# A change to a kernel

A Trainium2 kernel in raw Bass. Each change is traced through the code before it is run; then its result is given, and at the end why.

## The inputs

From the reference program:

~~~python
D_MODEL = 1024
BATCH = 1
SEQ = 256
DEPTH = 2
NSA_HEADS = 8
NSA_KV_GROUPS = 2
NSA_HPG = NSA_HEADS // NSA_KV_GROUPS
NSA_HEAD_DIM = 64
NSA_WIDTH = NSA_HEADS * NSA_HEAD_DIM
NSA_KV_WIDTH = NSA_KV_GROUPS * NSA_HEAD_DIM
NSA_N_KV = 6
CMP_BLOCK = 32
CMP_STRIDE = 16
SEL_BLOCK = 64
SEL_TOP_N = 16
WINDOW = 512
NSA_QBLOCK = 64
POOL_WINDOWS = (2, 4, 8, 16)
POOL_GROUPS = len(POOL_WINDOWS)
POOL_WIDTH = D_MODEL - NSA_WIDTH
POOL_GROUP_DIM = POOL_WIDTH // POOL_GROUPS
A_IN = NSA_WIDTH + NSA_N_KV * NSA_KV_WIDTH + 3 * NSA_HEADS + POOL_WIDTH
GLA_HEADS = 4
GLA_KEY_WIDTH = D_MODEL // 2
GLA_VAL_WIDTH = D_MODEL
GLA_DK = GLA_KEY_WIDTH // GLA_HEADS
GLA_DV = GLA_VAL_WIDTH // GLA_HEADS
GLA_GATE_RANK = 16
GLA_TAU = 16.0
GLA_CHUNK = 64
C_IN = 2 * GLA_KEY_WIDTH + 2 * GLA_VAL_WIDTH + GLA_GATE_RANK
D_FF = 4 * D_MODEL
N_EVEN = (DEPTH + 1) // 2
N_ODD = DEPTH // 2
ALPHA = (2 * DEPTH) ** 0.25
BETA = (8 * DEPTH) ** -0.25
LN_EPS = 1e-5
MASK_VALUE = -1e30
DEPTH_2 = 1
def setup_inputs(seed=0):
    out = dict(first_inputs(seed))
    for name, value in second_inputs(seed + 1).items():
        if name != "x":
            out[name + "_2"] = value
    return out
def setup_inputs(seed=0):
    import zlib
    import numpy as np
    out = dict(_drawn_inputs(seed))
    spreads = {}
    factors = {'a_cmp_pos': 8.0,
     'a_cmp_b1': 21.903,
     'c_gate_b': 5.487,
     'dn_norm_g_2': 2.846,
     'sgu_ln_g_2': 6.026,
     'sgu_ln_b_2': 37.303,
     'spatial_b_2': 2.9,
     'router_group_b_2': 6.204,
     'router_expert_b_2': 32.968,
     'ln2_b_2': 2.858}
    for name, (base, spread) in spreads.items():
        noise = np.random.default_rng([zlib.crc32(name.encode()), seed]).standard_normal(out[name].shape)
        drawn = base * np.exp(spread * noise) if base else spread * noise
        out[name] = __import__('jax').numpy.asarray(drawn.astype(out[name].dtype))
    for name, factor in factors.items():
        out[name] = (out[name] * factor).astype(out[name].dtype)
    return out
~~~

## The kernel

This version passes the check below. Parts that the changes do not touch are left out, as marked.

~~~python
from contextlib import ExitStack
import concourse.bass as bass
from concourse import mybir
ALU = mybir.AluOpType
ACT = mybir.ActivationFunctionType
AX = mybir.AxisListType
F32 = mybir.dt.float32
BF16 = mybir.dt.bfloat16
F32R = mybir.dt.float32r
P = 128
T = 256
TT = T // P
# ... lines 13 to 18 left out
PARTS = 3
CH = 64
# ... lines 21 to 27 left out
NEXP = 16
GROUPS = 4
PER_GROUP = NEXP // GROUPS
SLOT_TILES = GROUPS + 1
VECTORS = 16 * 14
# ... lines 33 to 38 stand in the diff
    with ExitStack() as ctx:
        def sb(name, shape, dt=F32):
            return ctx.enter_context(nc.sbuf_tensor(name, shape, dt))
        sems = {}
        def S(name):
            if name not in sems:
                sems[name] = ctx.enter_context(nc.semaphore(name))
            return sems[name]
        PS = ctx.enter_context(nc.psum_tensor("PS", [P, 8, BANK], F32))
        ring = sb("ring", [P, RING, PIECE])
        w_hi = sb("w_hi", [P, PARTS, PIECE], F32R)
        w_lo = sb("w_lo", [P, PARTS, PIECE], F32R)
# ... lines 51 to 54 left out
        o_lo = sb("o_lo", [P, KT, T], F32R)
        res = sb("res", [P, TT, D])
        gb = sb("gb", [P, 2, D])
        ident = sb("ident", [P, P])
        identb = sb("identb", [P, P], BF16)
# ... lines 60 to 67 stand in the diff
        vec = sb("vec", [P, P])
        cw = sb("cw", [P, P])
        w2c = sb("w2c", [CH, 2, 64])
        posc = cw[:, 96:P].rearrange("p (v k) -> p v k", v=2)
        NARROW = {"wga": (0, 24), "wsm": (192, 16), "wsm2": (320, 16)}
        NARROW_PARTS = (slice(0, 320), slice(320, 448))
# ... lines 74 to 89 left out
        st = sb("st", [P, 96])
        cst = sb("cst", [P, 4])
        s_ab = sb("s_ab", [P, TT, 16])
        s_sc = sb("s_sc", [P, 8, TT, 8])
# ... lines 94 to 100 stand in the diff
            pass
        expert = sb("expert", [P, 13584], F32R)
        def carve(off, *dims, p=P):
            n = 1
            for d in dims:
                n *= d
            v = AR[0:p, off:off + n]
            if len(dims) == 1:
                return v
            names = "abcd"[:len(dims)]
            kw = {names[i]: dims[i] for i in range(len(dims) - 1)}
            return v.rearrange(f"p ({' '.join(names)}) -> p {' '.join(names)}", **kw)
# ... lines 113 to 158 left out
        c_k2T, c_k2 = carve(8192, TT, 4, CH), carve(9216, 4, P)
# ... lines 160 to 165 left out
        s_q, s_k, s_v = carve(0, 4, T), carve(1024, 4, T), carve(2048, 4, T)
        s_o, s_on = s_q, s_k
        s_Bl, s_M = carve(1024, TT, 4, P), carve(2048, 8, P)
        s_WT = s_Bl
        s_z = res[:].rearrange("p t (k n) -> p (t k) n", n=T)
        DB = 3072
        s_D, s_DT, s_qd, s_Kb, s_Ti, s_R, s_Kd, s_Vb = (carve(DB + i * 1024, TT, 4, P) for i in range(8))
# ... lines 173 to 178 stand in the diff
        s_rn = carve(DB + 6156, 4 * BANK)
        s_gd = gb[:].rearrange("p t (k n) -> p (t k) n", n=T)
        s_gs = carve(11276, 8, T)
        s_y = carve(0, 8, T)
        u_u, u_v = carve(DB, TT, D), carve(13324, TT, D)
        u_w, u_wT = carve(DB + 2048, 8, P), carve(DB + 3072, 8, P)
# ... lines 185 to 249 left out
        for hb in range(2):
# ... lines 251 to 293 left out
        before = []
# ... lines 295 to 314 left out
        pieces_for = {}
# ... lines 316 to 323 left out
        def close(ins, name, chunk=None):
            bank, n = use[name]
            ins.then_inc(S(f"full{bank}"), 1)
# ... lines 327 to 330 left out
        def full(eng, name):
            bank, n = use[name]
            eng.wait_ge(S(f"full{bank}"), n + 1)
            return PS[:, bank, :]
        def evacuated(ins, name):
            ins.then_inc(S(f"evac{use[name][0]}"), 1)
# ... lines 337 to 339 left out
        turn = [0]
# ... lines 341 to 345 left out
        def _(pe):
# ... lines 347 to 582 left out
            def advance(steps, n=None):
                for i, _ in enumerate(steps):
                    if i + 1 == n:
                        return
# ... lines 587 to 1080 left out
            def head_transposes(what, hb, t, src):
                ps = claim(pe, (what, hb, t), nxt(0, 6))
                for h in range(4):
                    ins = nc.tensor.transpose(ps[:, h * P:(h + 1) * P], src[:, h, t * P:(t + 1) * P], ident[:])
                close(ins, (what, hb, t))
# ... lines 1086 to 1090 left out
            for hb in range(2):
                if hb == 0:
# ... lines 1093 to 1103 left out
                    pe.wait_ge(S("dn_gates"), 1)
                    ps = claim(pe, "gc", nxt())
                    for t in range(TT):
                        mm(ps[:, t * 8:t * 8 + 8], trif[:], s_sc[:, 1, t, :], start=True, stop=True)
# ... lines 1108 to 1128 left out
                if hb == 0:
                    fill = in_turn([(pair, "z", i, (6, 7)) for i in (0, 2)] + [(token_pair, "gd", i, (6, 7)) for i in (0, 2)])
                else:
                    fill = in_turn([(token_pair, "gs", i, (6, 7)) for i in (0, 2)] + [(token_pair, "uv", 6, (6, 7))])
                advance(fill, 6)
                for j in (2, 3):
                    norm_sums("qn", hb, j, 4, "qk_squares", qn_banks[j])
                turn[0] += 6
                advance(fill, 20)
                pe.wait_ge(S("qk_normed"), 4 * hb + 4)
                for what, rhs in (("kk", s_k), ("kq", s_q)):
                    for t in range(TT):
                        head_products(what, hb, t, rhs)
                for t in range(TT):
                    head_transposes("kt", hb, t, s_k)
                advance(fill, 6)
                for t in range(TT):
# ... lines 1146 to 1166 stand in the diff
                    for t in range(TT):
                        read_out(pe, ("Yl", hb, l, t))
                        read_out(pe, ("Rt", hb, l, t))
                        if l < LEVELS - 1:
                            ps = claim(pe, ("Tl", hb, l, t), nxt(0, 6))
                            for h in range(4):
                                ins = mm(ps[:, h * P:(h + 1) * P], s_R[:, t, h, :], s_Y[:, t, h, :], start=True, stop=True)
                            close(ins, ("Tl", hb, l, t))
                        else:
                            ps = claim(pe, ("Rl", hb, l, t), nxt(0, 6))
# ... lines 1177 to 1188 stand in the diff
                    read_out(pe, ("Rl", hb, LEVELS - 1, t))
                    ps = claim(pe, ("U", hb, t), nxt(0, 6))
                    for h in range(4):
                        ins = mm(ps[:, h * P:(h + 1) * P], s_R[:, t, h, :], s_Vb[:, t, h, :], start=True, stop=True)
                    close(ins, ("U", hb, t))
                ps = claim(pe, ("W", hb), nxt(0, 6))
                for h in range(4):
                    ins = mm(ps[:, h * P:(h + 1) * P], s_Kb[:, 1, h, :], s_R[:, 1, h, :], start=True, stop=True)
                close(ins, ("W", hb))
                advance(fill, 4)
# ... lines 1199 to 1202 left out
                for h in range(4):
                    ins = mm(ps[:, h * P:(h + 1) * P], s_Kd[:, 0, h, :], s_U[:, 0, h, :], start=True, stop=True)
# ... lines 1205 to 1209 left out
                advance(fill, 4)
# ... lines 1211 to 1216 left out
                advance(fill, 4)
# ... lines 1218 to 1224 left out
                advance(fill)
# ... lines 1226 to 1348 left out
        def _(ve):
            v = nc.vector
            steps = [0]
            def after(ins):
                steps[0] += 1
                ins.then_inc(S("vec_step"), 1)
                ve.wait_ge(S("vec_step"), steps[0])
            pieces = [0]
            def split_ahead(n, ahead=PARTS - 1):
                while pieces[0] < min(n + ahead, len(split)):
                    m = pieces[0]
                    pieces[0] += 1
                    ve.wait_ge(S("hi_split"), m + 1)
                    v.tensor_tensor(w_lo[:, m % PARTS], ring_at(index[split[m]]), w_hi[:, m % PARTS].bitcast(F32), ALU.subtract)\
                        .then_inc(S("pieces_split"), 1)
            def bank(name, ahead=PARTS - 1):
                split_ahead(pieces_for[name], ahead)
                return full(ve, name)
            def read(name, ahead=PARTS - 1):
                split_ahead(pieces_for[name], ahead)
                read_out(ve, name)
            def flat(ap):
                return ap.rearrange("p a b -> p (a b)")
            def split_operand(src, k):
                h, lo = flat(o_hi[:, k:k + 2]), flat(o_lo[:, k:k + 2])
                after(v.tensor_copy(h, src))
                v.tensor_tensor(lo, src, h.bitcast(F32), ALU.subtract).then_inc(S("o_split"), 1)
# ... lines 1376 to 1388 left out
            def normalize(t):
                ve.wait_ge(S("deviation"), n_norm[0] * TT + t + 1)
                after(v.reciprocal(st[:, 16 * t + 15:16 * t + 16], st[:, 16 * t + 14:16 * t + 15]))
                for n in range(2):
                    r = res[:, t, n * BANK:(n + 1) * BANK]
                    v.tensor_scalar(r, r, st[:, 16 * t + 12:16 * t + 13], st[:, 16 * t + 15:16 * t + 16], ALU.subtract, ALU.mult).then_inc(S("normed"), 1)
            def low_half(l, t, b):
# ... lines 1396 to 1401 left out
                v.tensor_tensor(x_lo[:, ks, ts], n_v[:, ks, ts], x_hi[:, ks, ts].bitcast(F32), ALU.subtract).then_inc(S("x_split"), 1)
# ... lines 1403 to 1412 left out
            def last_norm(l, alpha):
# ... lines 1414 to 1416 left out
                def centred(t):
                    ve.wait_ge(S("variance"), n_norm[0] * TT + t + 1)
                    for n in range(2):
                        r = half(res, t, n)
                        v.scalar_tensor_tensor(r, r, st[:, 16 * t + 12:16 * t + 13], half(gb, 0, n), ALU.subtract, ALU.mult).then_inc(S("centred"), 1)
# ... lines 1422 to 1501 left out
            def narrow_low(n):
                c = NARROW_PARTS[n]
                ve.wait_ge(S("narrow_hi"), n + 1)
                v.tensor_tensor(n_lo[:, c], narrow[:, c], n_hi[:, c].bitcast(F32), ALU.subtract).then_inc(S("narrow_split"), 1)
# ... lines 1506 to 1528 left out
            v.tensor_tensor(sc, sc, over_c(cmx), ALU.subtract).then_inc(S("c_shifted"), 1)
# ... lines 1530 to 1548 left out
            def weigh(n):
# ... lines 1550 to 1557 left out
                v.tensor_tensor(s, s, w.unsqueeze(2).broadcast_to([P, nh, nk]), ALU.mult).then_inc(S("probs"), 1)
# ... lines 1559 to 1577 left out
            def feed_forward(l, ln):
                for c in range(NFF):
# ... lines 1580 to 1596 left out
                    v.tensor_tensor(lo, h, hi.bitcast(F32), ALU.subtract).then_inc(S("hidden"), 1)
# ... lines 1598 to 1606 left out
            v.tensor_reduce(w_rc[:, 1], w_rt[:].rearrange("p k n -> p n k"), AX.X, ALU.add).then_inc(S("router_sums"), 1)
# ... lines 1608 to 1626 left out
            def to_end(c):
                o = c % 2 * CH + CH - 1
                return c_eb[:, c // 2, :, o:o + 1].broadcast_to([P, 4, CH])
            for t in range(TT):
                v.tensor_tensor(c_k2T[:, t], c_k[:, :, t * P:t * P + CH], to_end(2 * t), ALU.mult).then_inc(S("k_to_end"), 1)
            v.tensor_tensor(c_k3[:, :, CH:P], c_k[:, :, CH:P], to_end(1), ALU.mult)
            v.tensor_copy(c_q3[:, :, 0:CH], c_q[:, :, P:P + CH])
            v.tensor_tensor(c_q3[:, :, CH:P], c_q[:, :, P + CH:T], to_end(2), ALU.mult)
            ve.wait_ge(S("k_to_end"), 1)
            v.tensor_tensor(c_k3[:, :, 0:CH], c_k2T[:, 0], to_end(1), ALU.mult).then_inc(S("gla_scaled"), 1)
            for t in range(TT):
                ps = bank(("gatt", t)).rearrange("p (h c) -> p h c", h=4)
                evacuated(v.tensor_tensor(c_at[:, t], ps, tri[:].unsqueeze(1).broadcast_to([P, 4, P]), ALU.mult), ("gatt", t))
            ps = bank("goff")
            for t in range(TT):
                read(("gatt", t))
            evacuated(v.tensor_copy(c_at[0:CH].rearrange("p t h c -> p (t h) c")[:, :, CH:P], ps[0:CH].rearrange("p (h c) -> p h c", c=CH)), "goff")
# ... lines 1644 to 1646 left out
            split_ahead(pieces_for[("gr", 1)], PARTS)
            for h in range(4):
# ... lines 1649 to 1654 left out
                else:
                    read(("gr", h))
# ... lines 1657 to 1662 left out
            beta, g_, gcum, glast, f_kd, e_g, f_kb, y_ = (s_sc[:, i] for i in range(8))
# ... lines 1664 to 1668 left out
            read("ab", 0)
            v.tensor_tensor(y_, s_ab[:, :, 0:8], adt[:, 1:2].broadcast_to([P, TT, 8]), ALU.add).then_inc(S("ab_ready"), 1)
            split_ahead(pieces_for["ab"], 1)
            ve.wait_ge(S("ab_act"), 1)
            ve.wait_ge(S("ab_ready"), 1)
            v.tensor_scalar(beta, beta, 1.0, None, ALU.add)
# ... lines 1675 to 1680 stand in the diff
                                    g_[:, t, 4 * hb:4 * hb + 4].unsqueeze(2).broadcast_to([P, 4, P]), ALU.mult).then_inc(S("gate_rows"), 1)
            def gated(hb):
                split_ahead(pieces_for[("dn", hb, 0)], 1)
                ve.wait_ge(S("z_gate"), 4)
                read(("ot", hb, TT - 1))
# ... lines 1686 to 1693 left out
                for j in range(2):
                    k = 4 * hb + 2 * j
                    ve.wait_ge(S("dn_hi"), 2 * hb + j + 1)
                    v.tensor_tensor(flat(o_lo[:, k:k + 2]), flat(s_on[:, 2 * j:2 * j + 2]), flat(o_hi[:, k:k + 2]).bitcast(F32), ALU.subtract)\
                        .then_inc(S("o_split"), 1)
            ve.wait_ge(S("dn_gates"), 1)
            gate_rows(0)
            split_ahead(pieces_for["gc"], 1)
            ps = bank("gc", 0)
            evacuated(v.tensor_copy(s_sc[:, 2:4].rearrange("p a t h -> p (a t h)"), ps[:, 0:32]), "gc")
            read("gc", 0)
            v.tensor_tensor(f_kd, glast, gcum, ALU.subtract).then_inc(S("gate_diff"), 1)
            for hb in range(2):
                hs = slice(4 * hb, 4 * hb + 4)
# ... lines 1708 to 1711 left out
                if hb == 0:
                    ve.wait_ge(S("gate_exp"), 1)
                    v.tensor_tensor(f_kb, e_g, beta, ALU.mult)
                def convolve(n):
                    name = ("qkv"[n // 2], 2 * hb + n % 2)
                    read(name)
                    ve.wait_ge(S("raw_pad"), hb + 1)
                    if n >= 2:
                        ve.wait_ge(S("qkv_done"), 6 * hb + n - 1)
                    first = (n // 2) * 8 + 4 * hb + 2 * (n % 2)
                    for tap in range(3, -1, -1):
                        for m in range(2):
# ... lines 1724 to 1727 left out
                            else:
                                ins = v.scalar_tensor_tensor(o, x, wt, o, ALU.mult, ALU.add)
                        if tap:
                            after(ins)
                    ins.then_inc(S("convolved"), 1)
                for n in range(6):
                    convolve(n)
                    if (hb, n) == (0, 0):
                        split_ahead(pieces_for["gc"], 2)
                def per_head(ap, t):
                    return ap[:, t, hs].unsqueeze(2).broadcast_to([P, 4, P])
# ... lines 1739 to 1743 left out
                ve.wait_ge(S("qk_normed"), 4 * hb + 4)
                ve.wait_ge(S("decay_exp"), hb * TT + TT)
                v.tensor_tensor(s_qd[:, 1], s_qd[:, 1], s_q[:, :, P:T], ALU.mult).then_inc(S("q_decayed"), 1)
                for t in range(TT):
# ... lines 1748 to 1790 stand in the diff
                ps = bank(("vn", hb), 0)
                evacuated(v.tensor_tensor(flat(s_vn[:]), flat(s_U[:, 1]), ps, ALU.subtract), ("vn", hb))
                split_ahead(pieces_for[("ot", hb, TT - 1)], 1)
            gated(1)
            split_ahead(pieces_for[("uv", 0)], PARTS)
# ... lines 1796 to 1801 left out
            split_ahead(pieces_for[("uv", 1)], PARTS)
            for t in range(TT):
# ... lines 1804 to 1806 left out
                after(v.scalar_tensor_tensor(u_v[:, t, :], u_v[:, t, :], st[:, 16 * t + 12:16 * t + 13], res[:, 0, :], ALU.subtract, ALU.mult))
                v.scalar_tensor_tensor(u_v[:, t, :], u_v[:, t, :], st[:, 16 * t + 15:16 * t + 16], res[:, 1, :], ALU.mult, ALU.add)\
                    .then_inc(S("sgu_v"), 1)
            n_norm[0] += 1
            split_ahead(pieces_for[("uv", 2)], PARTS)
# ... lines 1812 to 1817 left out
            for t in range(TT):
                for j in range(2):
                    for i in range(2):
                        read(("uv", 2 * j + i))
                    ps = bank(("sp", t, j))
                    for g in range(4):
                        u = u_u[:, t, (4 * j + g) * P:(4 * j + g + 1) * P]
                        ins = v.scalar_tensor_tensor(u, ps[:, g * P:(g + 1) * P], col("sp_b", 4 * j + g), u, ALU.add, ALU.mult)
# ... lines 1826 to 1828 left out
            for j in range(4):
                ve.wait_ge(S("gated_hi"), j + 1)
                ps = bank(("gT", j))
                evacuated(v.tensor_tensor(flat(x_lo[:, 2 * j:2 * j + 2]), ps, flat(x_hi[:, 2 * j:2 * j + 2]).bitcast(F32), ALU.subtract), ("gT", j))
            for i in range(4):
# ... lines 1834 to 1838 left out
                v.tensor_tensor(y, y, sg, ALU.add).then_inc(S("y_rows"), 1)
# ... lines 1840 to 1865 left out
            def low_rows(t):
                ve.wait_ge(S("r_hi"), t + 1)
                v.tensor_tensor(r_lo[t], xt[:, t], r_hi[t].bitcast(F32), ALU.subtract).then_inc(S("r_split"), 1)
# ... lines 1869 to 1925 left out
            def low_half(h):
# ... lines 1927 to 1930 left out
                v.tensor_tensor(lo, r, w.bitcast(F32), ALU.subtract).then_inc(S("pieces_split" if h else "first_low"), 1)
# ... lines 1932 to 1942 left out
            v.tensor_tensor(sm(12, 1), sm(10, 1), sm(6, 1), ALU.subtract).then_inc(S("router_arg"), 1)
# ... lines 1944 to 1953 left out
            v.tensor_tensor(e_cl[:, :, 1], sm(8), e_cl[:, :, 0].bitcast(F32), ALU.subtract).then_inc(S("combined"), 1)
# ... lines 1955 to 1999 left out
        def _(act):
            a = nc.scalar.activation
            steps = [0]
            def after(ins):
                steps[0] += 1
                ins.then_inc(S("act_step"), 1)
                act.wait_ge(S("act_step"), steps[0])
            pieces = [0]
            def split_ahead(n, ahead=PARTS - 1):
                while pieces[0] < min(n + ahead, len(split)):
                    m = pieces[0]
                    pieces[0] += 1
                    arrived(act, split[m])
                    if m >= PARTS:
                        sem, value = release[split[m - PARTS]]
                        act.wait_ge(S(sem), value)
                    a(w_hi[:, m % PARTS], ring_at(index[split[m]]), ACT.Copy).then_inc(S("hi_split"), 1)
            def bank(name, ahead=PARTS - 1):
                split_ahead(pieces_for[name], ahead)
                return full(act, name)
            def read(name):
                split_ahead(pieces_for[name])
                read_out(act, name)
# ... lines 2023 to 2037 left out
            def direct_half(l, t, b, ahead=0):
                affine_half(l, t, b, x_hi, ahead).then_inc(S("x_hi_direct"), 1)
            def plain_half(l, t, b):
                evacuated(affine_half(l, t, b, n_v), (f"nT{l}", t, b, 0))
            def layer_norm(l, last=False):
# ... lines 2043 to 2045 left out
                if not last:
# ... lines 2047 to 2050 left out
                    a(x_hi[:, 4:8, 0:P], n_v[:, 4:8, 0:P], ACT.Copy).then_inc(S("x_hi"), 1)
# ... lines 2052 to 2060 left out
            for h in range(2):
                for j in (2 * h, 2 * h + 1):
                    ps = full(act, ("xT", j))
                    a(flat(x_hi[:, 2 * j:2 * j + 2]), ps, ACT.Copy).then_inc(S("x0_hi"), 1)
            half = slice(PIECE // 2, PIECE)
            arrived(act, split[0])
            a(w_hi[:, 0, half], ring[:, 0, half], ACT.Copy).then_inc(S("hi_split"), 1)
# ... lines 2068 to 2079 left out
            a(n_hi[:, NARROW_PARTS[0]], narrow[:, NARROW_PARTS[0]], ACT.Copy).then_inc(S("narrow_hi"), 1)
# ... lines 2081 to 2100 left out
            a(n_hi[:, NARROW_PARTS[1]], narrow[:, NARROW_PARTS[1]], ACT.Copy).then_inc(S("narrow_hi"), 1)
# ... lines 2102 to 2126 left out
            for t in range(TT):
                ps = bank(("o", t)).rearrange("p (i q) -> p i q", i=4)
                a(o_hi[:, 0:4, t * P:(t + 1) * P], ps, ACT.Copy).then_inc(S("attn_hi"), 1)
# ... lines 2130 to 2136 left out
            def feed_forward(l, ln):
# ... lines 2138 to 2142 left out
                for c in range(2, NFF):
                    for m in range(2):
# ... lines 2145 to 2147 left out
                        a(f_h[:, c % 4, m * T:(m + 1) * T], ps[:, T:], ACT.Copy).then_inc(S("low_part"), 1)
# ... lines 2149 to 2193 left out
            beta, g_, gcum, glast, f_kd, e_g, f_kb, y_ = (s_sc[:, i] for i in range(8))
# ... lines 2195 to 2211 left out
            def silu(hb, n):
                act.wait_ge(S("convolved"), 6 * hb + n + 1)
                dst = (s_q, s_k, s_v)[n // 2]
                a(flat(dst[:, 2 * (n % 2):2 * (n % 2) + 2]), flat(s_acc[:, n % 2]), ACT.Silu).then_inc(S("qkv_done"), 1)
# ... lines 2216 to 2228 left out
            def delta_norm(hb):
# ... lines 2230 to 2234 left out
                for j in range(2):
                    k = 4 * hb + 2 * j
                    act.wait_ge(S("dn_gated"), 4 * hb + 2 + j + 1)
                    a(flat(o_hi[:, k:k + 2]), flat(s_on[:, 2 * j:2 * j + 2]), ACT.Copy).then_inc(S("dn_hi"), 1)
# ... lines 2239 to 2245 left out
            a(beta, s_ab[:, :, 8:16], ACT.Exp, scale=-1.0)
            after(ins)
            a(f_kb, f_kb, ACT.Ln, bias=1.0).then_inc(S("ab_act"), 1)
# ... lines 2249 to 2251 left out
            split_ahead(pieces_for["gc"], 2)
            act.wait_ge(S("gate_diff"), 1)
            a(e_g, gcum, ACT.Exp)
            a(f_kd, f_kd, ACT.Exp).then_inc(S("gate_exp"), 1)
            for hb in range(2):
                if hb:
                    delta_norm(0)
                for t in range(TT):
                    ps = bank(("GB", hb, t), 1)
                    for h in range(4):
                        ins = a(s_D[:, t, h], ps[:, h * P:(h + 1) * P], ACT.Abs, scale=-1.0, bias=gcum[:, t, 4 * hb + h:4 * hb + h + 1])
# ... lines 2263 to 2267 left out
                for t in range(TT):
# ... lines 2269 to 2272 left out
                    a(flat(s_D[:, t]), flat(s_D[:, t]), ACT.Exp, scale=-1.0).then_inc(S("decay_exp"), 1)
# ... lines 2274 to 2281 left out
                act.wait_ge(S("qkv_done"), 6 * hb + 2)
# ... lines 2283 to 2287 left out
                act.wait_ge(S("qkv_done"), 6 * hb + 4)
                for n in range(2):
                    squares("qn", hb, 2 + n, s_k[:, 2 * n:2 * n + 2], "qk_squares")
                raw(hb, 5)
# ... lines 2292 to 2304 stand in the diff
                        copy(("Rt", hb, l, t), flat(s_R[:, t]))
                    keep_filled(("Yl", hb, l, TT - 1))
                for t in range(TT):
                    copy(("U", hb, t), flat(s_U[:, t]))
                copy(("W", hb), flat(s_WT[:, 1]))
                keep_filled(("W", hb))
                if hb == 0:
                    for i in range(4):
                        read(("z", i))
# ... lines 2314 to 2323 left out
            split_ahead(pieces_for[("uv", 0)], PARTS)
            for i in range(4):
                read(("uv", 4 + i))
# ... lines 2327 to 2331 left out
            split_ahead(pieces_for[("uv", 1)], PARTS)
# ... lines 2333 to 2336 left out
            for i in range(4):
                read(("gd", i))
                g = flat(s_gd[:, 2 * i:2 * i + 2])
                a(g, g, ACT.Sigmoid).then_inc(S("gd_gate"), 1)
            split_ahead(pieces_for[("uv", 2)], PARTS)
            for i in range(4):
                read(("gs", i))
# ... lines 2344 to 2349 left out
            for j in range(4):
                ps = bank(("gT", j))
                a(flat(x_hi[:, 2 * j:2 * j + 2]), ps, ACT.Copy).then_inc(S("gated_hi"), 1)
            for j in range(4):
                ps = bank(("yT", j)).rearrange("p (k t) -> p k t", k=4)
                a(o_hi[:, 4 * (j // 2):4 * (j // 2) + 4, j % 2 * P:(j % 2 + 1) * P], ps, ACT.Copy).then_inc(S("y_hi"), 1)
# ... lines 2356 to 2358 left out
            def rounded_r(t):
                act.wait_ge(S("xt_ready"), 4 * TT + t + 1)
                a(r_hi[t], xt[:, t], ACT.Copy).then_inc(S("r_hi"), 1)
# ... lines 2362 to 2377 left out
            def rounded_half(chunk, h):
                w, r = (x.rearrange("p (u k n) -> p u k n", u=2, n=W)[:, :, 2 * h:2 * h + 2]
                        for x in (w_hi[:, part[chunk] % PARTS], ring_at(index[chunk])))
                a(w, r, ACT.Copy).then_inc(S("hi_split" if h else "first_high"), 1)
# ... lines 2382 to 2391 left out
            sem, value = release[split[part[("gu", 1)] - PARTS]]
# ... lines 2393 to 2404 left out
            def hidden_high(e):
                for s in tiles_of(e):
                    ps = bank(("hT", e, s))[:, 0:T].rearrange("p (k n) -> p k n", k=2)
                    c = slice(parity(e, s) * P, parity(e, s) * P + P)
                    a(e_hi[:, :, c], ps, ACT.Copy).then_inc(S("expert_hi"), 1)
            def rows_high(e):
                for s in tiles_of(e):
                    for half in range(2):
                        ps = bank(("y", s, half))
                        a(e_y[s][0][:, half * BANK:(half + 1) * BANK], ps, ACT.Copy).then_inc(S("expert_rows"), 1)
            def rest_high(ks):
                for k in ks:
                    evacuated(a(xs_hi[:, k], bank(("xsh", k), 1)[:, 0:3 * P], ACT.Copy), ("xsh", k))
            def placement_out(j):
                ps = bank(("PT", j))
                n = min(2, SLOT_TILES - 2 * j)
                evacuated(a(flat(e_PT[:, 2 * j:2 * j + n]), ps[:, 0:n * T], ACT.Copy), ("PT", j))
# ... lines 2422 to 2434 left out
            a(e_hi, ps, ACT.Copy).then_inc(S("expert_hi"), 1)
# ... lines 2436 to 2438 left out
        def _(pool):
            gp = nc.gpsimd
            steps = [0]
            def after(ins):
                steps[0] += 1
                ins.then_inc(S("pool_step"), 1)
                pool.wait_ge(S("pool_step"), steps[0])
# ... lines 2446 to 2448 left out
            def load_affine(n, rows=gb):
                for i in range(2):
                    gp.dma_start(rows[:, i, :], AFF[n][i].unsqueeze(0).broadcast_to([P, D])).then_inc(S("affine"), 16)
            def keep(ap, pattern, base, mult, fill=0.0):
                after(gp.affine_select(out=ap, in_=ap, compare_op=ALU.is_ge, fill=fill, base=base, pattern=pattern, channel_multiplier=mult))
            def grid(ap, b):
                return ap.rearrange("p (k b) -> p k b", b=b)
            after(gp.memset(ident[:], 1.0))
# ... lines 2457 to 2473 stand in the diff
            gp.iota(slot_no[:].bitcast(mybir.dt.int32), pattern=[[1, SLOT_TILES * P]], base=1, channel_multiplier=0)
            after(gp.memset(onesb[:], 1.0))
            gp.tensor_copy(slot_no[:], slot_no[:].bitcast(mybir.dt.int32))
            gp.tensor_scalar(cma[:], cmk[:], -1.0, -NEG, ALU.add, ALU.mult).then_inc(S("consts"), 1)
            for g in range(4):
                gp.memset(a_rc[:, g, 16:T], 1.0 / (2 << g))
            after(gp.tensor_copy(a_rc[:, 0, 0:16], a_ci.bitcast(mybir.dt.int32)))
            for g in range(3, -1, -1):
                ins = gp.tensor_scalar(a_rc[:, g, 0:16], a_rc[:, 0, 0:16], float(2 << g), None, ALU.min)
# ... lines 2483 to 2497 stand in the diff
            pool.wait_ge(S("vec_consts"), 1)
            for j in range(2):
                read_out(pool, ("au", j))
            E = 16 + T
            after(gp.tensor_tensor(ub[:, :, 1:E], ua[:, :, 1:E], ua[:, :, 0:E - 1], ALU.add))
            after(gp.tensor_tensor(uc[:, 1:4, 3:E], ub[:, 1:4, 3:E], ub[:, 1:4, 1:E - 2], ALU.add))
            after(gp.tensor_tensor(ub[:, 2:4, 7:E], uc[:, 2:4, 7:E], uc[:, 2:4, 3:E - 4], ALU.add))
            after(gp.tensor_tensor(uc[:, 3:4, 15:E], ub[:, 3:4, 15:E], ub[:, 3:4, 7:E - 8], ALU.add))
            for g, src in enumerate((ub, uc, ub, uc)):
                ins = gp.tensor_tensor(a_r[:, g], src[:, g, 16:E], a_rc[:, g], ALU.mult)
            after(ins)
            gp.tensor_tensor(a_r, a_r, ua[:, :, 16:E], ALU.subtract).then_inc(S("pooled"), 1)
            def affine(n, l):
                for t in range(TT):
# ... lines 2512 to 2515 left out
                    after(gp.tensor_tensor(xt[:, t, :], res[:, t, :], gb[:, 0, :], ALU.mult))
                    gp.tensor_tensor(xt[:, t, :], xt[:, t, :], gb[:, 1, :], ALU.add).then_inc(S("xt_ready"), 1)
# ... lines 2518 to 2523 left out
            gp.dma_start(gw2[0:16, :], A["c_gate_w2"][0]).then_inc(S("gate_w"), 16)
            gp.dma_start(gw2[16:17, :], A["c_gate_b"]).then_inc(S("gate_w"), 16)
# ... lines 2526 to 2528 left out
            affine(3, 3)
            def bmask(ap):
                return ap.unsqueeze(1).broadcast_to([P, 4, P])
            for hb in range(2):
# ... lines 2533 to 2543 stand in the diff
            pool.wait_ge(S("sp_w"), 16)
            gp.affine_select(out=u_w, in_=u_w, compare_op=ALU.is_ge, fill=0.0, base=0, pattern=[[0, 8], [-1, P]],
                             channel_multiplier=1).then_inc(S("sp_w_masked"), 1)
            read_out(pool, ("yd", 3))
# ... lines 2548 to 2552 left out
        def _(sp):
# ... lines 2554 to 2573 left out
            def load_small():
# ... lines 2575 to 2585 left out
                load(brt[:, 0:4], A["router_group_b_2"].broadcast_to([P, 4]))
                load(brt[:, 4:20], A["router_expert_b_2"].broadcast_to([P, 16]))
                load(adt[:, 0], A["a_log_2"].broadcast_to([P, 8]))
# ... lines 2589 to 2602 left out
            for n, (name, parts) in enumerate(chunks):
                if n == RING:
                    load_vectors()
                if n >= RING:
# ... lines 2607 to 2609 left out
                    else:
                        sp.wait_ge(S(f"full{cmp_used[0]}"), cmp_used[1] + 1)
# ... lines 2612 to 2657 left out
~~~

## The check

Each version is built for the chip and then run in the instruction-level simulator with its race detector on. The run must end, and the outputs must be finite and agree with the reference within bounds. A version can fail by a data race, a semaphore race, a deadlock, NaN or inf, wrong values, a read of memory that it has not written, or a refusal by the build. The simulator fills memory that was never written with NaN and refuses most reads of bytes that still belong to an earlier tile.

## Change 1, to the kernel above

~~~diff
--- before.py
+++ after.py
@@ -33,6 +33,10 @@
 SMALL = 16 * 8
 FIRST_SMALL = 16 * 3
 LEVELS = 7
+BASE = 4
+SUB = 1 << BASE
+SQ = 32
+REP = 4
 def build(nc, A, out):
     def bc(ap, shape):
         return ap.broadcast_to(shape)
@@ -60,8 +64,6 @@
         maskb = sb("maskb", [P, P], BF16)
         ones = sb("ones", [P, P])
         tri = sb("tri", [P, P])
-        tril = sb("tril", [P, P])
-        blk = sb("blk", [P, P])
         cmk = sb("cmk", [P, TT, 16])
         cma = sb("cma", [P, TT, 16])
         hmask = sb("hmask", [P, 4])
@@ -94,7 +96,7 @@
         sb("spacer", [P, 56])
         with nc.sbuf_tensor("n_hi", [P, 448], F32R) as n_hi, nc.sbuf_tensor("n_lo", [P, 448], F32R) as n_lo, \
                 nc.sbuf_tensor("s_vn", [P, 4, P], F32) as s_vn, nc.sbuf_tensor("trif", [P, P], F32) as trif, \
-                nc.sbuf_tensor("lvl", [P, LEVELS, P], BF16) as lvl, nc.sbuf_tensor("lvl0", [P, P], F32) as lvl0:
+                nc.sbuf_tensor("lvl", [P, LEVELS - BASE, P], BF16) as lvl, nc.sbuf_tensor("unit", [P, SQ], F32) as unit:
             pass
         ring_e = sb("ring_e", [P, PIECE + 64])
         with nc.sbuf_tensor("AR", [P, 15500], F32) as AR:
@@ -173,6 +175,7 @@
         s_A, s_Y, s_U, s_QK = s_D, s_D, s_D, s_DT
         s_B = carve(0, TT, 4, P)
         s_S = carve(DB + 7 * 1024, 4, P)
+        i_rows, i_low, i_inv, i_out, i_term = (carve(DB + o, n) for o, n in ((6160, 8 * SQ), (6416, 1056), (7472, 288), (7760, 256), (8016, 128)))
         s_acc = carve(DB + 3072, 2, 2, T)
         s_raw = carve(DB + 4096, 2, 2, 3 + T)
         s_sq = carve(DB + 5132, 2, 2, T)
@@ -1146,21 +1149,20 @@
                     read_out(pe, ("kk", hb, t))
                     each_turned(("at", hb, t), s_A, t)
                 advance(fill, 8)
-                for l in range(1, LEVELS):
-                    if l == 2:
-                        turn[0] += 2
+                pe.wait_ge(S("qkv_done"), 6 * hb + 6)
+                for t in range(TT):
+                    head_transposes("vt", hb, t, s_v)
+                advance(fill, 20)
+                pe.wait_ge(S("blocks_inverted"), hb + 1)
+                for l in range(BASE, LEVELS):
                     for t in range(TT):
-                        if l == 1:
-                            pe.wait_ge(S("first_level"), hb * TT + t + 1)
-                        else:
-                            pe.wait_ge(S("level_mask"), (hb * (LEVELS - 2) + l - 2) * TT + t + 1)
+                        pe.wait_ge(S("level_mask"), (hb * (LEVELS - BASE) + l - BASE) * TT + t + 1)
+                        if l > BASE:
                             read_out(pe, ("Tl", hb, l - 1, t))
                         ps = claim(pe, ("Yl", hb, l, t), nxt(0, 6))
                         for h in range(4):
                             ins = mm(ps[:, h * P:(h + 1) * P], s_Bl[:, t, h, :], s_Ti[:, t, h, :], start=True, stop=True)
                         close(ins, ("Yl", hb, l, t))
-                    if l == 1:
-                        turn[0] += 2
                     for t in range(TT):
                         each_turned(("Rt", hb, l, t), s_Ti, t)
                     advance(fill, 4)
@@ -1177,12 +1179,7 @@
                             for h in range(4):
                                 ins = mm(ps[:, h * P:(h + 1) * P], s_Y[:, t, h, :], s_R[:, t, h, :], start=True, stop=True)
                             close(ins, ("Rl", hb, l, t))
-                    if l == 2:
-                        pe.wait_ge(S("qkv_done"), 6 * hb + 6)
-                        for t in range(TT):
-                            head_transposes("vt", hb, t, s_v)
-                    else:
-                        advance(fill, 4)
+                    advance(fill, 4)
                 for t in range(TT):
                     read_out(pe, ("kt", hb, t))
                     read_out(pe, ("vt", hb, t))
@@ -1675,6 +1672,13 @@
             after(v.scalar_tensor_tensor(y_, y_, 0.0, f_kb, ALU.max, ALU.add))
             v.reciprocal(beta, beta)
             v.scalar_tensor_tensor(g_, y_, -1.0, adt[:, 0:1].broadcast_to([P, TT, 8]), ALU.mult, ALU.mult).then_inc(S("dn_gates"), 1)
+            ve.wait_ge(S("dn_gates"), 1)
+            minus_beta = y_
+            v.tensor_scalar(minus_beta, beta, -1.0, None, ALU.mult)
+            for i in range(P // SQ):
+                d = slice(SQ * i, SQ * (i + 1))
+                ins = v.tensor_copy(unit[d], ident[d, d])
+            after(ins)
             def gate_rows(hb):
                 for t in range(TT):
                     v.tensor_tensor(s_M[:, 4 * t:4 * t + 4], trif[:].unsqueeze(1).broadcast_to([P, 4, P]),
@@ -1748,43 +1752,50 @@
                     ps = bank(("kk", hb, t), 1)
                     ve.wait_ge(S("decay_masked"), hb * TT + t + 1)
                     for h in range(4):
-                        ins = v.scalar_tensor_tensor(s_A[:, t, h], ps[:, h * P:(h + 1) * P], beta[:, t, 4 * hb + h:4 * hb + h + 1], s_D[:, t, h],
+                        ins = v.scalar_tensor_tensor(s_A[:, t, h], ps[:, h * P:(h + 1) * P], minus_beta[:, t, 4 * hb + h:4 * hb + h + 1], s_D[:, t, h],
                                                      ALU.mult, ALU.mult)
                     evacuated(ins, ("kk", hb, t))
                 def four(ap):
                     return ap.unsqueeze(1).broadcast_to([P, 4, P])
-                def inverse_start(o, x, m, t):
-                    after(v.tensor_tensor(o[:, t], x[:, t], four(m), ALU.mult))
-                    return v.scalar_tensor_tensor(o[:, t], o[:, t], -1.0, four(ident[:]), ALU.mult, ALU.add)
                 for t in range(TT):
                     ps = bank(("kq", hb, t), 1)
                     evacuated(v.tensor_tensor(s_QK[:, t].rearrange("p h t -> p (h t)"), ps, s_DT[:, t].rearrange("p h t -> p (h t)"), ALU.mult),
                               ("kq", hb, t))
+                split_ahead(pieces_for[("at", hb, TT - 1)], 1)
+                ve.wait_ge(S("inverse_rows"), hb + 1)
+                v.transpose(i_low[:, 0:SQ * SQ], i_rows.rearrange("p (a j) -> p j a", j=SQ).unsqueeze(2).broadcast_to([P, SQ, REP, 8]))
+                ins = v.transpose(i_inv[:, 0:8 * SQ], unit[:].unsqueeze(2).broadcast_to([P, SQ, 8]))
+                for j in range(SUB - 1):
+                    after(ins)
+                    low = i_low.rearrange("p (u e) -> p u e", u=2)[:, :, SQ * j + j + 1:SQ * j + SUB]
+                    inv = i_inv.rearrange("p (u e) -> p u e", u=2)[:, :, 0:REP * SQ].rearrange("p u (c i) -> p u c i", i=SQ)
+                    shape = [P, 2, SUB // REP, SUB - 1 - j]
+                    term = i_term[:, 0:2 * SUB // REP * (SUB - 1 - j)].rearrange("p (u c i) -> p u c i", u=2, c=SUB // REP)
+                    after(v.tensor_tensor(term, low.unsqueeze(2).broadcast_to(shape), inv[:, :, :, j:j + 1].broadcast_to(shape), ALU.mult))
+                    ins = v.tensor_tensor(inv[:, :, :, j + 1:SUB], inv[:, :, :, j + 1:SUB], term, ALU.add)
+                after(ins)
+                after(v.transpose(i_out, i_inv[:, 0:8 * SQ]))
+                ve.wait_ge(S("inverse_zero"), hb + 1)
+                for i in range(P // SQ):
+                    d = slice(SQ * i, SQ * (i + 1))
+                    ins = v.tensor_copy(s_Ti[d].rearrange("p t h n -> p (t h) n")[:, :, d], i_out[d].rearrange("p (n a) -> p a n", n=SQ))
+                ins.then_inc(S("blocks_inverted"), 1)
+                ve.wait_ge(S("qkv_done"), 6 * hb + 6)
                 for t in range(TT):
-                    read(("kk", hb, t), 1)
-                    inverse_start(s_Ti, s_A, lvl0[:], t)
+                    ps = bank(("kt", hb, t), 1).rearrange("p (h d) -> p h d", h=4)
+                    o, f = ((s_Kd, f_kd), (s_Kb, f_kb))[t]
+                    evacuated(v.tensor_tensor(o[:, t], ps, per_head(f, t), ALU.mult), ("kt", hb, t))
                 for t in range(TT):
-                    read(("at", hb, t), 1)
-                    v.tensor_tensor(s_Bl[:, t], s_B[:, t], four(lvl[:, 1]), ALU.mult).then_inc(S("first_level"), 1)
-                for l in range(1, LEVELS):
+                    ps = bank(("vt", hb, t), 1).rearrange("p (h d) -> p h d", h=4)
+                    evacuated(v.tensor_tensor(s_Vb[:, t], ps, per_head(beta, t), ALU.mult), ("vt", hb, t))
+                for l in range(BASE, LEVELS):
                     for t in range(TT):
                         name, o = ("Tl", s_Ti) if l < LEVELS - 1 else ("Rl", s_R)
-                        ahead = PARTS - 1 if l > 2 else 1
-                        if l > 1:
-                            read(("Tl", hb, l - 1, t), ahead)
-                        ps = bank((name, hb, l, t), ahead)
+                        if l > BASE:
+                            read(("Tl", hb, l - 1, t))
+                        ps = bank((name, hb, l, t))
                         x = o[:, t].rearrange("p h t -> p (h t)")
-                        evacuated(v.tensor_tensor(x, x, ps, ALU.subtract), (name, hb, l, t))
-                    if l == 1:
-                        ve.wait_ge(S("qkv_done"), 6 * hb + 6)
-                        for t in range(TT):
-                            ps = bank(("kt", hb, t), 1).rearrange("p (h d) -> p h d", h=4)
-                            o, f = ((s_Kd, f_kd), (s_Kb, f_kb))[t]
-                            evacuated(v.tensor_tensor(o[:, t], ps, per_head(f, t), ALU.mult), ("kt", hb, t))
-                    if l == 2:
-                        for t in range(TT):
-                            ps = bank(("vt", hb, t), 1).rearrange("p (h d) -> p h d", h=4)
-                            evacuated(v.tensor_tensor(s_Vb[:, t], ps, per_head(beta, t), ALU.mult), ("vt", hb, t))
+                        evacuated(v.tensor_tensor(x, x, ps, ALU.add), (name, hb, l, t))
                 ps = bank(("su", hb), 0)
                 evacuated(v.tensor_copy(flat(s_S), ps), ("su", hb))
                 read(("U", hb, 1), 0)
@@ -2292,13 +2303,19 @@
                 rnorm("qn", hb, 4, 1.0, "qk_rnorm")
                 split_ahead(pieces_for[("kk", hb, 0)])
                 keep_filled(("kk", hb, 0))
+                for t in range(TT):
+                    read(("kk", hb, t))
+                for i in range(P // SQ):
+                    d = slice(SQ * i, SQ * (i + 1))
+                    ins = a(i_rows[d].rearrange("p (a n) -> p a n", n=SQ), s_A[d].rearrange("p t h n -> p (t h) n")[:, :, d], ACT.Copy)
+                ins.then_inc(S("inverse_rows"), 1)
                 act.wait_ge(S("q_decayed"), hb + 1)
                 for t in range(TT):
                     copy(("at", hb, t), flat(s_B[:, t]))
                 keep_filled(("at", hb, TT - 1))
                 silu(hb, 4)
                 silu(hb, 5)
-                for l in range(1, LEVELS):
+                for l in range(BASE, LEVELS):
                     for t in range(TT):
                         copy(("Yl", hb, l, t), flat(s_Y[:, t]))
                     for t in range(TT):
@@ -2457,17 +2474,15 @@
             keep(ident[:], [[-1, P]], 0, 1)
             keep(ident[:], [[1, P]], 0, -1)
             gp.tensor_copy(identb[:], ident[:]).then_inc(S("identity"), 1)
-            for ap in (tri[:], tril[:], blk[:], lvl0[:], cmk[:], hmask[:], lvl[:], trif[:]):
+            for ap in (tri[:], cmk[:], hmask[:], lvl[:], trif[:]):
                 ins = gp.memset(ap, 1.0)
             gp.memset(caus, 0.0)
             after(gp.iota(a_ci.bitcast(mybir.dt.int32), pattern=[[1, 16]], base=1, channel_multiplier=0))
             keep(caus, [[-1, P]], 0, 1, NEG)
             gp.tensor_copy(maskb[:], caus)
-            for ap in (tri[:], tril[:], blk[:]):
-                keep(grid(ap, CH), [[-CH, P // CH], [0, CH]], 0, 1)
-                keep(grid(ap, CH), [[CH, P // CH], [0, CH]], CH - 1, -1)
+            keep(grid(tri[:], CH), [[-CH, P // CH], [0, CH]], 0, 1)
+            keep(grid(tri[:], CH), [[CH, P // CH], [0, CH]], CH - 1, -1)
             keep(tri[:], [[1, P]], 0, -1)
-            keep(tril[:], [[-1, P]], -1, 1)
             keep(cmk[:], [[P, TT], [-16, 16]], -31, 1)
             keep(hmask[:], [[-32, 4]], 0, 1)
             keep(hmask[:], [[32, 4]], 31, -1)
@@ -2483,15 +2498,12 @@
             ins.then_inc(S("win_counts"), 1)
             keep(trif[:], [[1, P]], 0, -1)
             gp.tensor_copy(trib[:], trif[:])
-            for l in range(LEVELS):
+            for l in range(BASE, LEVELS):
                 b = 1 << l
-                ap = grid(lvl[:, l], 2 * b)
+                ap = grid(lvl[:, l - BASE], 2 * b)
                 keep(ap, [[-2 * b, P // 2 // b], [0, 2 * b]], 0, 1)
                 keep(ap, [[2 * b, P // 2 // b], [0, 2 * b]], b - 1, -1)
                 keep(ap, [[0, P // 2 // b], [1, 2 * b]], -b, 0)
-            keep(grid(lvl0[:], 2), [[-2, P // 2], [0, 2]], -1, 1)
-            keep(grid(lvl0[:], 2), [[2, P // 2], [0, 2]], 1, -1)
-            keep(grid(lvl0[:], 2), [[0, P // 2], [-1, 2]], 0, 0)
             load_affine(0)
             pool.wait_ge(S("win_recip"), 1)
             ua, ub, uc = a_u
@@ -2533,11 +2545,14 @@
                 for t in range(TT):
                     pool.wait_ge(S("decay_exp"), hb * TT + t + 1)
                     gp.tensor_tensor(s_DT[:, t], s_D[:, t], bmask(trif[:]), ALU.mult).then_inc(S("decay_masked"), 1)
-                for l in range(2, LEVELS):
+                pool.wait_ge(S("convolved"), 6 * (hb + 1))
+                gp.memset(s_Ti, 0.0).then_inc(S("inverse_zero"), 1)
+                for l in range(BASE, LEVELS):
                     for t in range(TT):
                         read_out(pool, ("at", hb, t))
-                        full(pool, ("Yl", hb, l - 1, t))
-                        gp.tensor_tensor(s_Bl[:, t], s_B[:, t], bmask(lvl[:, l]), ALU.mult).then_inc(S("level_mask"), 1)
+                        if l > BASE:
+                            full(pool, ("Yl", hb, l - 1, t))
+                        gp.tensor_tensor(s_Bl[:, t], s_B[:, t], bmask(lvl[:, l - BASE]), ALU.mult).then_inc(S("level_mask"), 1)
             pool.wait_ge(S("o_split"), TT + 2 + 4 + 4)
             load_affine(4, res)
             gp.dma_start(u_w, A["spatial_w_2"][0].rearrange("g t s -> t g s")).then_inc(S("sp_w"), 16)
~~~

### Trace

1. Hunks in order.
- Constants: BASE=4, SUB=16, SQ=32, REP=4.
- SBUF: `tril`, `blk` and `lvl0` go. `lvl` shrinks to 3 levels. `unit` [P,32] F32 is new.
- AR: five scratch views `i_*`.
- PE: levels 1..3 go, `vt` transposes move ahead of the levels, a wait on `blocks_inverted` is added, and the `turn` bumps go.
- DVE: `minus_beta` and `unit` are written, a 16-wide substitution is added, `kt`/`vt` evacuations move, and SUBTRACT becomes ADD.
- ACT: copies the diagonal blocks to `i_rows` and increments `inverse_rows`.
- Pool: fewer masks, and a memset of `s_Ti` that increments `inverse_zero`.

2. Space. The early group was 1792+1792+2048+512+1792+512 = 8448 bytes. It is now 1792+1792+2048+512+768+128 = 7040. `ring_e` is allocated after that group is released and keeps its own size, so nothing grows. No printed line still reads `tril`, `blk` or `lvl0`.

3. AR addresses, with DB=3072. `s_Ti` is 7168..8192, `s_R` 8192..9216, `s_Kd` 9216..10240, `s_Vb` 10240..11264. `i_rows` is 9232..9488, `i_low` 9488..10544, `i_inv` 10544..10832, `i_out` 10832..11088, `i_term` 11088..11216. The scratch is disjoint from itself and lies inside Kd/Vb. `s_rn` (9228..11276) also lies there. Can ACT overwrite `s_rn` while it is read? ACT first does `read(("kk", hb, t))`, and PE issued kk only after `pe.wait_ge(S("qk_normed"), 4 * hb + 4)`. Normalisation is therefore complete.

4. `minus_beta = y_`. The last printed reader of `y_` is the `g_` instruction, and `ve.wait_ge(S("dn_gates"), 1)` waits for it. `reciprocal(beta, beta)` precedes it on a FIFO engine, so beta has landed too. `after(ins)` covers both `minus_beta` and `unit`. Each `unit[d]` and `ident[d, d]` start in the same quadrant.

5. First transpose. Input order is (j, rep, a), 32·4·8 = 1024 elements. Block j holds A_a[p', j] at column rep·8+a. The 32×32 transpose gives partition rep·8+a the value A_a[p', j] at 32j+p'. It writes 1024 of the 1056 elements. Is the unwritten tail read? With u=1, j=14 the read is 528+448+15 = 991, inside 1024. Since 528 = 32·16+16, u=1 reaches column 16+j and row 16+i, the second 16-block.

6. Second transpose. `unit` expands to (n, 8), 256 elements. Output is partition rep·8+a, block b, row p', equal to 1 where p' = 4b+rep. The halves are 144 = 4·32+16 apart, so u=1 is blocks 4..7 at rows 16 up. The highest element touched is 144+96+15 = 255, which is written.

7. Substitution. j=0: shape [P,2,4,15], term 120 of 128 elements. j=7: eight rows, 64 elements. j=14: one row, 8 elements. Each trip adds A'[i,j]·X[j] to X[i], with A' = -L, which solves (I+L)X=I. `low` and `inv` both hold matrix a = q%8 on partition q. The next trip's `after(ins)` orders X[j] and the reuse of `term`, and `after(...)` on the multiply orders term to add. At most three free dimensions are used, and all operands span 128 partitions from partition 0.

8. Output. The transpose gives `i_out[p', n·8+a]` = T_a[p', n], and `p (n a) -> p a n` reads exactly that. The off-diagonal 16-blocks inside each 32-block remain zero from the unit start. The rest of `s_Ti` comes from the Pool memset.

9. Does the memset race? `s_Ti` shares bytes with `s_raw` (7168..8204). Pool waits `convolved` 6, then 12, so the last convolution has read its raw rows and the raw writes precede it. On hb=1 the old Ti readers were already ordered before those raw writes. DVE copies only after `inverse_zero`, and PE reads only after `blocks_inverted`. DVE holds no Pool dependency at that place that could form a cycle.

10. Signs. Mask l puts p in the first half and the column in the second, so Bl^T is the -L block. Y = -L·T, Tl = R^T·Y = -T·L·T, and ADD matches. Rl is its transpose, added into `s_R`. The diagonal and upper part of A are never used, since masks and slices take only i>j.

11. `level_mask`: hb=0 waits run 1..6, hb=1 7..12, and Pool gives 3·2 per hb. At l=4 Pool waits `at` to be evacuated. `at` follows the `kt` transposes on PE, so overwriting `s_k` with `s_Bl` is safe. For l>4, `full(pool, ("Yl", hb, l - 1, t))` protects Bl.

12. PSUM turns, relative: kk 0,1; kq 2,3; kt 4,5; at 0,1; vt 2,3; Yl 4,5; Rt 0,1; Tl 2,3. vt needs kq evacuated, done before the inverse. Yl needs kt evacuated, which DVE does after `blocks_inverted` without needing Yl. Tl needs vt evacuated, next in DVE order. The removed bumps leave no cycle here.

13. Scratch against Kd/Vb. DVE writes `s_Kd` and `s_Vb` after the copies out of `i_out`, on its FIFO. ACT's `i_rows` was consumed by the first transpose, which has been waited for. `s_Kb[1]` over `s_acc` keeps its `qkv_done` wait. ACT overwrites `s_A` as `s_Y` only after its own block copies, and after PE's `at`.

14. Waits. DVE waits `inverse_rows`; ACT needs only kk evacuated, which DVE has done. PE waits `qkv_done` 6hb+6, which ACT gives after copying `at`. PE's weight piece in `advance(fill, 8)` is supplied by DVE in `bank(("kk", hb, t), 1)`, and that of `advance(fill, 20)` by `bank(("vt", ...), 1)`.

15. Open question: fill outputs in banks 6 and 7. ACT drains something at `keep_filled`, next after the first Yl. If one fill pair both closes and is followed by another claim inside the 28 steps between `at` and Yl, PE would stall. The printed steps total 8+20+3·8 = 52 here, against 8+6·8-4 = 52 before, so only their placement moved. The pair length and `keep_filled` are left out, so this is a residual risk rather than a finding.

16. Weighing. No printed line gives a fault. The riskiest new access is the `s_Ti` memset over `s_raw`, closed by `pool.wait_ge(S("convolved"), 6 * (hb + 1))` and `ve.wait_ge(S("inverse_zero"), hb + 1)`. The forecast is a pass, with a hang through the fill banks as the main alternative.

Verdict before the run: it passes the check (chance of passing: 75 in 100).

### Result

The version failed with a data race.

~~~text
RaceCondition: Single-core race (core 0)
WRITE(AR) without proper synchronization with prior op READ(AR) which is DVE instruction #667, but this WRITE is only synchronized with DVE instructions through #666.
Prior Instruction I-8588 : DVE TensorCopy wait:S[inverse_zero]>=1 out=[dt.float32@AR_set+7168:[[15500, 32], [128, 8], [1, 32]]] in=[dt.float32@AR_set+10832:[[15500, 32], [1, 8], [8, 32]]] 
Current Instruction I-8602 : DVE TensorTensor wait:S[full5]>=38 out=[dt.float32@AR_set+10752:[[15500, 128], [1, 512]]] in=[dt.float32@PS_set+2560:[[4096, 128], [1, 512]], dt.float32@s_sc_set+8:[[128, 128], [1, 4], [0, 128]]] op=AluOpType.mult  update:S[evac5]++1
~~~

## Trying a fix

The prior READ, I-8588, is DVE #667: the first of four copies from `i_out` (10832..11088) into `s_Ti`, carrying `inverse_zero>=1`. The current WRITE, I-8602, fills `s_Vb[:, 1]`, 10752..11264, so it covers all of `i_out`. Synchronization through #666 is the transpose into `i_out`, the last instruction under `after(...)`. The last copy increments `blocks_inverted`, but only PE waits for it; the `vt` transposes precede that PE wait, so `full5>=38` carries no order from the copies. Change 1 placed `i_out` under `s_Vb` and relied on DVE queue order. A repair must make DVE wait for the last copy before that write. A wait right after the increment covers all four copies and both later evacuations; `s_Kd` and `s_Vb[:, 0]` overlap only scratch whose reads `after` already covers.

~~~diff
--- before.py
+++ after.py
@@ -1781,4 +1781,5 @@
                     ins = v.tensor_copy(s_Ti[d].rearrange("p t h n -> p (t h) n")[:, :, d], i_out[d].rearrange("p (n a) -> p a n", n=SQ))
                 ins.then_inc(S("blocks_inverted"), 1)
+                ve.wait_ge(S("blocks_inverted"), hb + 1)
                 ve.wait_ge(S("qkv_done"), 6 * hb + 6)
                 for t in range(TT):
~~~

The new wait counts the increment on DVE's last copy, so all reads of `i_out` end before `s_Vb[:, 1]` is written, in both passes over `hb`. DVE has already issued that increment, so the wait adds no cycle; the second increment comes after the first wait. Trace steps 5 to 12 hold on recount. What remains is a later fault hidden by this one, chiefly the fill through banks 6 and 7 or the guard of `ring_e`, both in left-out lines. Chance of passing: 84 in 100.

The patched version passed the check.

The pass confirms that the missing DVE wait was what the checker reported, with no further fault that this check finds; the patched version was not run on a chip. The patch cures the reported race and keeps the whole change. Both `kt` evacuations and `s_Vb[:, 0]` now also stand behind the wait, though only `s_Vb[:, 1]` meets `i_out`. The wait could stand just before that write. It is not the only possible repair, as the try's "must" suggests: an `i_out` placed outside `s_Vb` would not need it.

## Why change 1 failed

The deciding rule comes from the message: queue order between two DVE compute instructions does not count as synchronization, even for a write after a read. None of DVE's other waits after the copies began covers them. `qkv_done` comes from ACT, and the `kt` and `vt` banks come from PE work that needs nothing from the copies. Before the change `i_out` did not exist. The older scratch `s_rn` also lies under `s_Vb`, but DVE waits for `qk_normed` at `4 * hb + 4` before this part, so normalisation is complete by then.

On a chip the order very likely already held. The Vector page's held model starts the first `kt` multiply, whose output starts in quadrant 0 after a copy into quadrant 3, only when every earlier Vector instruction has finished. The checker objects where that page would not (chip: not run).

The trace in hindsight. Step 13 went wrong: "DVE writes `s_Kd` and `s_Vb` after the copies out of `i_out`, on its FIFO". It took issue order as the closing fact and did not ask which semaphore wait covered the four copies. Step 3 already had the ranges of the scratch and had placed it inside Kd/Vb. The printed code wraps the preceding transpose and each substitution trip in `after(...)`, but ends the copies with a bare `then_inc`. Listing DVE's next waits and following each back would have shown the gap. Step 12 even noted that `vt` needs kq evacuated, which is "done before the inverse".

Step 16's "No printed line gives a fault" is therefore false, and it named the wrong riskiest access: the memset was properly closed, the reuse of `i_out` was not. Step 15's worry about the fill banks did not materialise, since the patched version passes with the same `advance` calls. The byte sums and the 52 against 52 recount correctly.

To carry over. When scratch is carved over buffers that DVE writes later, find for the scratch's last reader on DVE a semaphore wait or an explicit drain on that engine before the overlapping write, a wait being one that covers the reader directly or through other engines' waits; under this checker, queue order between two DVE compute instructions does not close a write after a read.
